# A change to a kernel

A Trainium2 kernel in Tile for eight cores. Each change is traced through the code before it is run; then its result is given, and at the end why.

## The inputs

From the reference program:

~~~python
D_MODEL = 1024
BATCH = 1
SEQ = 2048
DEPTH = 1
N_META = 16
EPS = 1e-6
A_HEADS = 4
A_DK = 128
A_DV = 128
A_CONV = 4
A_CHUNK = 64
A_WK = A_HEADS * A_DK
A_WV = A_HEADS * A_DV
B_HEADS = 4
B_DK = 128
B_DV = 128
B_CHUNK = 16
B_WK = B_HEADS * B_DK
B_WV = B_HEADS * B_DV
PROJ_SPLITS = (A_WK, A_WK, A_WV, A_HEADS, A_HEADS, A_WV, B_WK, B_WK, B_WV, B_WV, D_MODEL, D_MODEL)
PROJ_WIDTH = sum(PROJ_SPLITS)
kernel_name = 'hybrid_gdn_hgrn2_gated_merge'
_first_inputs = setup_float32
_narrow_inputs = setup_float32
~~~

The reference program's inputs, by name, type and shape, before any split over the cores:

~~~text
x: bfloat16 [1, 2048, 1024]
meta_tokens: bfloat16 [16, 1024]
norm_w: bfloat16 [1, 1024]
w_in: bfloat16 [1, 1024, 6152]
conv_w: bfloat16 [1, 4, 1536]
a_log: bfloat16 [1, 4]
dt_bias: bfloat16 [1, 4]
gnorm_a: bfloat16 [1, 128]
gnorm_b: bfloat16 [1, 128]
hgrn_lower_bounds: bfloat16 [1, 512]
w_branch_a: bfloat16 [1, 512, 1024]
w_branch_b: bfloat16 [1, 512, 1024]
w_out: bfloat16 [1, 1024, 1024]
final_norm_w: bfloat16 [1024]
~~~

## The kernel

This version passes the check below.

~~~python
import numpy as np
import ml_dtypes
from concourse import mybir
import concourse.bass as bass
BF = mybir.dt.bfloat16
F32 = mybir.dt.float32
U16 = mybir.dt.uint16
ACT = mybir.ActivationFunctionType
OP = mybir.AluOpType
GROUPS = [list(range(8))]
def input_shard_spec():
    return {}
def _tables():
    p = np.arange(128)
    r, c = p[:, None], p[None, :]
    blk = (r // 32 == c // 32) & (r % 32 < 16) & (c % 32 < 16)
    sel = np.zeros((128, 4))
    for h in range(4):
        sel[32 * h : 32 * h + 16, h] = 1
    cols = [r == c, r <= c, r > c, (r <= c) & blk, (r > c) & blk, np.ones((128, 128)), sel]
    um, lm = [], []
    for s in (2, 4, 8, 16, 32, 64, 128):
        m = (r // s == c // s) & (r % s < s // 2) & (c % s >= s // 2)
        um.append(m)
        lm.append(m.T)
    cat = lambda l: np.concatenate([np.asarray(x, np.float32) for x in l], axis=1).astype(ml_dtypes.bfloat16)
    selm = np.zeros((8, 35, 152), np.float32)
    for q in range(8):
        for m in range(16):
            selm[q, m, 132 + m] = 1
            for h in range(4):
                selm[q, m, 32 * h + m] = 1
        for j in range(3):
            selm[q, 13 + j if q == 0 else 32 + j, 149 + j] = 1
    return cat(cols), cat(um + lm), selm.astype(ml_dtypes.bfloat16)
def kernel(tc, ins, outs):
    nc = tc.nc
    V, S, G, T, SY = nc.vector, nc.scalar, nc.gpsimd, nc.tensor, nc.sync
    cbf, msk, selm = _tables()
    cbf_d = nc.inline_tensor(cbf, name="ctab")
    msk_d = nc.inline_tensor(msk, name="mtab")
    selm_d = nc.inline_tensor(selm, name="selm")
    x_d = ins["x"][0]
    out_d = outs[0][0]
    def bc(ap, shape):
        return ap.to_broadcast(shape)
    with (
        tc.sbuf_pool(name="per", bufs=1) as per,
        tc.sbuf_pool(name="wp", bufs=8) as wp,
        tc.sbuf_pool(name="tp", bufs=2) as tp,
        tc.psum_pool(name="pp", bufs=3) as pp,
        tc.psum_pool(name="sp", bufs=4) as sp,
        tc.psum_pool(name="mp", bufs=1) as mp,
    ):
        cnt = [0, "ld"]
        def stage(n):
            cnt[1] = n
        NB = {"h2": 3, "f4": 2, "h1": 3, "f2": 4, "tmp4": 2, "sf": 2, "st": 2, "lf": 2}
        def T_(shape, dt=BF, pool=per, tag=None):
            cnt[0] += 1
            n = f"{cnt[1]}_{cnt[0]}"
            if tag in NB:
                return pool.tile(shape, dt, name=n, tag=tag, bufs=NB[tag])
            if tag:
                return pool.tile(shape, dt, name=n, tag=tag)
            return pool.tile(shape, dt, name=n)
        def big():
            return T_([128, 512], F32, sp, "sc")
        ph = {"set": None, "bar": None, "cur": []}
        NOSYNC = mybir.DependencyInfo(mybir.DependencyClass.NoSync, mybir.DependencyReason.DATA)
        LE, SG, SI = "natural_log_exp_and_others", "sigmoid_and_others", "silu_and_others"
        def act(st, *args, **kw):
            if ph["set"] != st:
                bar = S.preload_act_table_set(st)
                for i in ph["cur"]:
                    tc.add_manual_dep(bar.ins, i.ins.name, NOSYNC, reason="table set")
                ph.update(set=st, bar=bar, cur=[])
            i = S.activation(*args, **kw)
            tc.add_manual_dep(i.ins, ph["bar"].ins.name, NOSYNC, reason="table set")
            ph["cur"].append(i)
            return i
        WU = T_([128, 512], BF, per, "A3")
        G.memset(WU[:], 1.0)
        pw = T_([128, 512], F32, mp, "mp")
        for i in range(14):
            T.matmul(pw[:], lhsT=WU[:, 0:128], rhs=WU[:], start=True, stop=True)
        AUX = T_([35, 1024], BF, per, "A8")
        V.memset(AUX[:], 0.0)
        X = T_([128, 2, 1024])
        pid = nc.sync.partition_id()
        SY.dma_start(out=X[:], in_=x_d[bass.ds(pid * 256, 256), :].rearrange("(a p) d -> p a d", p=128))
        SY.dma_start(out=AUX[32:35, :], in_=x_d[bass.ds(((pid + 7) & 7) * 256 + 253, 3), :])
        SELM = T_([35, 152])
        SY.dma_start(out=SELM[:], in_=selm_d[bass.ds(pid, 1), :, :].rearrange("o r c -> (o r) c"))
        C = T_([128, cbf.shape[1]])
        S.dma_start(out=C[:], in_=cbf_d[:, :])
        SV = T_([58, 128])
        S.dma_start(out=SV[48:56, :], in_=ins["norm_w"][0].rearrange("(j p) -> j p", p=128))
        S.dma_start(out=AUX[0:16, :], in_=ins["meta_tokens"][:, :])
        G.dma_start(out=SV[0:48, :], in_=ins["conv_w"][0].rearrange("t (j p) -> (t j) p", p=128))
        G.dma_start(out=SV[56:57, :], in_=ins["gnorm_a"][:, :])
        G.dma_start(out=SV[57:58, :], in_=ins["gnorm_b"][:, :])
        WAB = T_([128, 8, 8])
        wv = ins["w_in"][0].rearrange("(k p) c -> p k c", p=128)
        G.dma_start(out=WAB[:], in_=wv[:, :, 1536:1544])
        ALDT = T_([128, 2, 4])
        G.dma_start(out=ALDT[:, 0, :], in_=ins["a_log"][0].partition_broadcast(128))
        G.dma_start(out=ALDT[:, 1, :], in_=ins["dt_bias"][0].partition_broadcast(128))
        def wload(c0):
            w = T_([128, 8, 512], BF, wp, "w")
            SY.dma_start(out=w[:], in_=wv[:, :, c0 : c0 + 512])
            return w
        Wk = wload(512)
        Wf = wload(2568)
        MK = T_([128, msk.shape[1]])
        SY.dma_start(out=MK[:], in_=msk_d[:, :])
        Wv = wload(1024)
        Wq = wload(0)
        Wbq = wload(2056)
        Wi = wload(3080)
        Wz = wload(1544)
        Wg = wload(3592)
        Wga = [wload(4104), wload(4616)]
        Wgb = [wload(5128), wload(5640)]
        def bload(name):
            w = T_([128, 4, 1024], BF, wp, "w")
            SY.dma_start(out=w[:], in_=ins[name][0].rearrange("(k p) c -> p k c", p=128))
            return w
        WBA, WBB = bload("w_branch_a"), bload("w_branch_b")
        WO = []
        for n in range(2):
            w = T_([128, 8, 512], BF, wp, "w")
            SY.dma_start(out=w[:], in_=ins["w_out"][0].rearrange("(k p) c -> p k c", p=128)[:, :, 512 * n : 512 * n + 512])
            WO.append(w)
        FNW = T_([128, 1024])
        G.dma_start(out=FNW[:], in_=ins["final_norm_w"][:].partition_broadcast(128))
        IDN, MLE, MGT, MLEB, MGTB, ONES = (C[:, 128 * i : 128 * i + 128] for i in range(6))
        SEL = C[:, 768:772]
        UM = [MK[:, 128 * i : 128 * i + 128] for i in range(7)]
        LM = [MK[:, 896 + 128 * i : 1024 + 128 * i] for i in range(7)]
        CV = T_([128, 4], F32)
        V.memset(CV[:, 0:1], 1e-6)
        V.memset(CV[:, 1:2], 128e-12)
        V.memset(CV[:, 2:3], 128e-6)
        V.memset(CV[:, 3:4], 1.0)
        SELF = T_([128, 4], F32)
        G.tensor_copy(SELF[:], SEL)
        EPS, EPSA, EPSB, ONE1 = (CV[:, i : i + 1] for i in range(4))
        stage("norm")
        SS = T_([128, 3], F32)
        V.memset(SS[:], 0.0)
        junk = T_([128, 1024], BF, tp, "h2")
        act(LE, junk[:], X[:, 0, :], ACT.Square, accum_out=SS[:, 0:1])
        junk2 = T_([128, 1024], BF, tp, "h2")
        V.scalar_tensor_tensor(junk2[:], X[:, 1, :], 1.0, X[:, 1, :], OP.mult, OP.mult, accum_out=SS[:, 1:2])
        junk3 = T_([128, 1024], BF, tp, "h2")
        act(LE, junk3[0:35, :], AUX[:, :], ACT.Square, accum_out=SS[0:35, 2:3])
        RL = T_([128, 3], F32)
        act(LE, RL[:], SS[:], ACT.Ln, bias=EPS, scale=1.0 / 1024)
        RS = T_([128, 3], F32)
        act(LE, RS[:], RL[:], ACT.Exp, scale=-0.5)
        DG = T_([128, 2, 128])
        for a in range(2):
            V.tensor_scalar(DG[:, a, :], IDN, RS[:, a : a + 1], None, OP.mult)
        SELS = T_([35, 152])
        V.tensor_scalar(SELS[:], SELM[:], RS[0:35, 2:3], None, OP.mult)
        pv = T_([128, 1024], BF, sp, "sc")
        T.transpose(pv[:, 0:58], SV[:, :], IDN[0:58, 0:58])
        SVT = T_([128, 58], F32)
        V.tensor_copy(SVT[:], pv[:, 0:58])
        CW = lambda t, j: SVT[:, 12 * t + j : 12 * t + j + 1]
        NW = lambda k: SVT[:, 48 + k : 49 + k]
        GNA, GNB = SVT[:, 56:57], SVT[:, 57:58]
        XA = T_([128, 8, 408], BF, per, "A11")
        for k in range(8):
            pa = T_([128, 512], F32, sp, "sc")
            T.matmul(pa[:, 0:152], lhsT=AUX[:, 128 * k : 128 * k + 128], rhs=SELS[:, :], start=True, stop=True)
            for a in range(2):
                T.matmul(pa[:, 152 + 128 * a : 280 + 128 * a], lhsT=X[:, a, 128 * k : 128 * k + 128], rhs=DG[:, a, :], start=True, stop=True)
            if k % 2:
                S.activation(XA[:, k, :], pa[:, 0:408], ACT.Copy, scale=NW(k))
            else:
                V.tensor_scalar(XA[:, k, :], pa[:, 0:408], NW(k), None, OP.mult)
        XM = XA[:, :, 0:128]
        XT = XA[:, :, 128:408]
        def projT(w, c, off=24):
            n = 280 - off
            ps = T_([128, 512], F32, pp, "pp")
            for k in range(8):
                T.matmul(ps[:, 0:n], lhsT=w[:, k, 128 * c : 128 * c + 128], rhs=XT[:, k, off:280], start=k == 0, stop=k == 7)
            return ps
        stage("ab")
        pab = T_([128, 512], F32, mp, "mp")
        for i in range(3):
            for k in range(8):
                lt = XM[:, k, :] if i == 2 else XT[:, k, 24 + 128 * i : 152 + 128 * i]
                T.matmul(pab[:, 8 * i : 8 * i + 8], lhsT=lt, rhs=WAB[:, k, :], start=k == 0, stop=k == 7)
        pab3 = pab[:, 0:24].rearrange("p (i c) -> p i c", i=3)
        Y = T_([128, 3, 8], F32)
        V.tensor_scalar(Y[:, :, 0:4], pab3[:, :, 0:4], -1.0, None, OP.mult)
        V.tensor_tensor(Y[:, :, 4:8], pab3[:, :, 4:8], bc(ALDT[:, 1, :].unsqueeze(1), [128, 3, 4]), OP.add)
        YA = T_([128, 3, 8], F32)
        V.scalar_tensor_tensor(YA[:], Y[:], -1.0, Y[:], OP.mult, OP.max)
        act(LE, YA[:], YA[:], ACT.Exp, scale=-1.0)
        act(LE, YA[:], YA[:], ACT.Ln, bias=ONE1)
        SPL = T_([128, 3, 8], F32)
        V.scalar_tensor_tensor(SPL[:], Y[:], 0.0, YA[:], OP.max, OP.add)
        EA = T_([128, 4], F32)
        act(LE, EA[:], ALDT[:, 0, :], ACT.Exp)
        BE = T_([128, 3, 4], F32)
        act(LE, BE[:], SPL[:, :, 0:4], ACT.Exp, scale=-1.0)
        GG = T_([128, 3, 4], F32)
        V.scalar_tensor_tensor(GG[:], SPL[:, :, 4:8], -1.0, bc(EA[:].unsqueeze(1), [128, 3, 4]), OP.mult, OP.mult)
        g9 = T_([128, 9], F32)
        b9 = T_([128, 9], F32)
        for dst, src in ((g9, GG), (b9, BE)):
            V.tensor_copy(dst[:, 0:8].rearrange("p (h a) -> p a h", a=2), src[:, 0:2, :])
            tmp = T_([128, 4], F32, tp, "tmp4")
            V.tensor_tensor(tmp[:], src[:, 2, :], SEL, OP.mult)
            V.reduce_sum(dst[:, 8:9], tmp[:], axis=mybir.AxisListType.X)
        ghi = T_([128, 9])
        V.tensor_copy(ghi[:], g9[:])
        glo = T_([128, 9])
        V.tensor_tensor(glo[:], g9[:], ghi[:], OP.subtract)
        GL = T_([128, 2, 9, 128], BF, per, "A2")
        for i, gs in enumerate((ghi, glo)):
            for ch in range(9):
                V.tensor_scalar(GL[:, i, ch, :], MLEB if ch == 8 else MLE, gs[:, ch : ch + 1], None, OP.mult)
        stage("convk")
        SQ = {n: T_([128, 4, 276], BF, per, "SQ" + n) for n in "qkv"}
        DCW = T_([128, 4096], BF, per, "A9")[:].rearrange("p (i h t c) -> p i h t c", i=2, h=4, t=4)
        def conv_pe(n, w, base, i):
            for h in range(4):
                n0 = 20 * i
                ps = projT(w, h, n0)
                pb = T_([128, 280], BF, tp, "pb")
                S.copy(pb[:, n0:280], ps[:, 0 : 280 - n0])
                pc = T_([128, 512], F32, pp, "pp")
                for t in range(4):
                    T.matmul(pc[:, n0:276], lhsT=DCW[:, i, h, t, :], rhs=pb[:, 1 + n0 + t : 277 + t], start=t == 0, stop=t == 3)
                act(SI, SQ[n][:, h, n0:276], pc[:, n0:276], ACT.Silu)
        def conv_proj(n, w, base):
            for h in range(4):
                ps = projT(w, h, 0)
                j = base + h
                acc = T_([128, 512], F32, tp, "f2")[:, 0:276]
                S.activation(acc, ps[:, 4:280], ACT.Copy, scale=CW(3, j))
                for t in (2, 1, 0):
                    V.scalar_tensor_tensor(acc, ps[:, 1 + t : 277 + t], CW(t, j), acc, OP.mult, OP.add)
                act(SI, SQ[n][:, h, :], acc, ACT.Silu)
        conv_proj("k", Wk, 4)
        for i, base in enumerate((8, 0)):
            for h in range(4):
                for t in range(4):
                    G.tensor_scalar(DCW[:, i, h, t, :], IDN, CW(t, base + h), None, OP.mult)
        KM = T_([128, 4, 32])
        V.memset(KM[:], 0.0)
        V.tensor_copy(KM[:, :, 0:16], SQ["k"][:, :, 0:16])
        stage("knorm")
        KR = SQ["k"][:, :, 20:276]
        K2 = T_([128, 4, 256], BF, per, "A3")
        for h in range(4):
            V.tensor_tensor(K2[:, h, :], KR[:, h, :], KR[:, h, :], OP.mult)
        KM2 = T_([128, 128])
        KMf = KM[:].rearrange("p h t -> p (h t)")
        V.tensor_tensor(KM2[:], KMf, KMf, OP.mult)
        pn = T_([128, 512], F32, mp, "mp")
        for ch in range(8):
            h, a = divmod(ch, 2)
            T.matmul(pn[:, ch : ch + 1], lhsT=K2[:, h, 128 * a : 128 * a + 128], rhs=ONES[:, 0:1], start=True, stop=True)
        T.matmul(pn[:, 8:9], lhsT=KM2[:], rhs=ONES[:, 0:1], start=True, stop=True)
        LNK = T_([128, 9], F32)
        act(LE, LNK[:], pn[:, 0:9], ACT.Ln, bias=EPS)
        RN = T_([128, 9], F32)
        act(LE, RN[:], LNK[:], ACT.Exp, scale=-0.5)
        IRN = T_([128, 9], F32)
        act(LE, IRN[:], LNK[:], ACT.Exp, scale=0.5)
        RNB = T_([128, 9], F32)
        V.tensor_tensor(RNB[:], RN[:], b9[:], OP.mult)
        CC = T_([128, 9], F32)
        V.tensor_tensor(CC[:], RNB[:], RN[:], OP.mult)
        CCN = T_([128, 9], F32)
        V.tensor_scalar(CCN[:], CC[:], -1.0, None, OP.mult)
        def KTc(ch):
            if ch == 8:
                return KMf
            h, a = divmod(ch, 2)
            return SQ["k"][:, h, 20 + 128 * a : 148 + 128 * a]
        def QTc(ch):
            h, a = divmod(ch, 2)
            return SQ["q"][:, h, 20 + 128 * a : 148 + 128 * a]
        stage("decay")
        DT = T_([128, 9, 128], BF, per, "A4")
        EGB = T_([128, 8, 128], BF, per, "A5")
        for q in range(3):
            n = 1 if q == 2 else 4
            ps = big()
            for i in range(2):
                T.matmul(ps[:, 0 : 128 * n], lhsT=MGTB if q == 2 else MGT, rhs=GL[:, i, 4 * q : 4 * q + n, :].rearrange("p c i -> p (c i)"), start=i == 0, stop=i == 1)
            act(LE, DT[:, 4 * q : 4 * q + n, :].rearrange("p c i -> p (c i)"), ps[:, 0 : 128 * n], ACT.Exp)
        for q in range(2):
            ps = big()
            for i in range(2):
                T.matmul(ps[:], lhsT=ONES, rhs=GL[:, i, 4 * q : 4 * q + 4, :].rearrange("p c i -> p (c i)"), start=i == 0, stop=i == 1)
            act(LE, EGB[:, 4 * q : 4 * q + 4, :].rearrange("p c i -> p (c i)"), ps[:], ACT.Exp)
        pst = T_([128, 512], F32, mp, "mp")
        for ci, (m, mb) in enumerate(((MLE, MLEB), (MGT, MGTB), (ONES, None))):
            for i, gs in enumerate((ghi, glo)):
                T.matmul(pst[:, 9 * ci : 9 * ci + 8], lhsT=m, rhs=gs[:, 0:8], start=i == 0, stop=i == 1)
            if mb is not None:
                for i, gs in enumerate((ghi, glo)):
                    T.matmul(pst[:, 9 * ci + 8 : 9 * ci + 9], lhsT=mb, rhs=gs[:, 8:9], start=i == 0, stop=i == 1)
        EC = T_([128, 26], F32)
        act(LE, EC[:], pst[:, 0:26], ACT.Exp)
        EGLE, EGGT, EGT = EC[:, 0:9], EC[:, 9:18], EC[:, 18:26]
        DTC = T_([128, 9, 128])
        G.tensor_tensor(DTC[:], DT[:], bc(MLE.unsqueeze(1), [128, 9, 128]), OP.mult)
        KGT = T_([128, 9], F32)
        V.tensor_tensor(KGT[:], RN[:], EGGT, OP.mult)
        stage("Bf")
        FS = T_([128, 4, 276], F32, per, "A6")
        KA = T_([128, 4, 276])
        for h in range(4):
            ps = projT(Wf, h, 0)
            act(SG, FS[:, h, :], ps[:, 4:280], ACT.Sigmoid)
            act(SG, KA[:, h, :], ps[:, 4:280], ACT.Sigmoid, scale=-1.0)
        stage("Bq")
        QB = T_([128, 4, 256])
        for h in range(4):
            ps = projT(Wbq, h)
            act(SI, QB[:, h, :], ps[:, 0:256], ACT.Silu)
        stage("U")
        U = T_([128, 9, 128])
        L = T_([128, 9, 128])
        X0 = T_([128, 9, 128])
        X1 = T_([128, 9, 128])
        for t in (X0, X1):
            G.tensor_copy(t[:], bc(IDN.unsqueeze(1), [128, 9, 128]))
        NG = [4, 4, 1]
        for q in range(3):
            n = NG[q]
            ps = big()
            for i in range(n):
                ch = 4 * q + i
                T.matmul(ps[:, 128 * i : 128 * i + 128], lhsT=KTc(ch), rhs=KTc(ch), start=True, stop=True)
                V.scalar_tensor_tensor(U[:, ch, :], ps[:, 128 * i : 128 * i + 128], CCN[:, ch : ch + 1], DT[:, ch, :], OP.mult, OP.mult)
            pl = T_([128, 1024], BF, sp, "sc")
            for i in range(n):
                T.transpose(pl[:, 128 * i : 128 * i + 128], U[:, 4 * q + i, :], IDN)
            S.copy(L[:, 4 * q : 4 * q + n, :].rearrange("p c i -> p (c i)"), pl[:, 0 : 128 * n])
        stage("inv")
        def um(m, n):
            return bc(m.bitcast(U16).unsqueeze(1), [128, n, 128])
        def half(t, hh, second):
            v = t.rearrange("p c (b s) -> p c b s", s=2 * hh)
            return v[:, :, :, hh : 2 * hh] if second else v[:, :, :, 0:hh]
        def halfm(m, n, hh, second):
            v = m.bitcast(U16).rearrange("p (b s) -> p b s", s=2 * hh)
            v = v[:, :, hh : 2 * hh] if second else v[:, :, 0:hh]
            return bc(v.unsqueeze(1), [128, n, 64 // hh, hh])
        def ph4(ps, n, hh):
            return ps[:, 0 : 64 * n].rearrange("p (c b s) -> p c b s", c=n, s=hh)
        YS = T_([128, 9, 128])
        G.memset(YS[:], 0.0)
        GR = [(0, 4), (4, 5)]
        for c0, n in GR:
            sl = slice(c0, c0 + n)
            V.copy_predicated(half(X0[:, sl, :], 1, True), halfm(UM[0], n, 1, True), half(U[:, sl, :], 1, True))
            V.copy_predicated(half(X1[:, sl, :], 1, False), halfm(LM[0], n, 1, False), half(L[:, sl, :], 1, False))
        for lv in range(1, 6):
            hh = 1 << lv
            for c0, n in GR:
                if lv > 3:
                    n = 4
                sl = slice(c0, c0 + n)
                ps = big()
                for i in range(n):
                    T.matmul(ps[:, 64 * i : 64 * i + 64], lhsT=L[:, c0 + i, :], rhs=half(X0[:, c0 + i : c0 + i + 1, :], hh, True), start=True, stop=True)
                S.copy(half(YS[:, sl, :], hh, True), ph4(ps, n, hh))
                pz = big()
                for i in range(n):
                    T.matmul(pz[:, 64 * i : 64 * i + 64], lhsT=X1[:, c0 + i, :], rhs=half(YS[:, c0 + i : c0 + i + 1, :], hh, True), start=True, stop=True)
                pzt = big()
                for i in range(n):
                    T.matmul(pzt[:, 64 * i : 64 * i + 64], lhsT=YS[:, c0 + i, :], rhs=half(X1[:, c0 + i : c0 + i + 1, :], hh, False), start=True, stop=True)
                V.copy_predicated(half(X0[:, sl, :], hh, True), halfm(UM[lv], n, hh, True), ph4(pz, n, hh))
                V.copy_predicated(half(X1[:, sl, :], hh, False), halfm(LM[lv], n, hh, False), ph4(pzt, n, hh))
        for c0 in (0, 4):
            ps = big()
            for i in range(4):
                T.matmul(ps[0:64, 64 * i : 64 * i + 64], lhsT=L[64:128, c0 + i, 0:64], rhs=X0[64:128, c0 + i, 64:128], start=True, stop=True)
            ys = T_([64, 4, 64], BF, tp, "ys")
            S.copy(ys[:].rearrange("p c i -> p (c i)"), ps[0:64, 0:256])
            pz = big()
            for i in range(4):
                T.matmul(pz[0:64, 64 * i : 64 * i + 64], lhsT=X1[0:64, c0 + i, 0:64], rhs=ys[:, i, :], start=True, stop=True)
            V.tensor_copy(X0[0:64, c0 : c0 + 4, 64:128], pz[0:64, 0:256].rearrange("p (c i) -> p c i", c=4))
        stage("ktok")
        VK = T_([128, 9, 256], BF, per, "A10")
        AK = T_([128, 9, 256])
        pk = T_([128, 1024], BF, sp, "sc")
        for ch in range(8):
            T.transpose(pk[:, 128 * ch : 128 * ch + 128], KTc(ch), IDN)
        pk3 = pk[:].rearrange("p (c i) -> p c i", c=8)
        V.scalar_tensor_tensor(VK[:, 0:8, 128:256], pk3, -1.0, bc(EGLE[:, 0:8].unsqueeze(2), [128, 8, 128]), OP.mult, OP.mult)
        for ch in range(8):
            S.activation(AK[:, ch, 128:256], pk3[:, ch, :], ACT.Copy, scale=KGT[:, ch : ch + 1])
        pk = T_([128, 1024], BF, sp, "sc")
        T.transpose(pk[:, 0:128], KMf, IDN)
        V.tensor_scalar(VK[:, 8, 128:256], pk[:, 0:128], EGLE[:, 8:9], None, OP.mult)
        V.tensor_scalar(AK[:, 8, 128:256], pk[:, 0:128], KGT[:, 8:9], None, OP.mult)
        stage("Bsc")
        def real(t):
            return t[:, :, 20:276]
        QK = T_([128, 4, 256], BF, per, "A7")
        G.tensor_tensor(QK[:], QB[:], real(KA), OP.mult)
        pd = T_([128, 512], F32, mp, "mp")
        for ch in range(8):
            h, a = divmod(ch, 2)
            T.matmul(pd[:, ch : ch + 1], lhsT=QK[:, h, 128 * a : 128 * a + 128], rhs=ONES[:, 0:1], start=True, stop=True)
        PD = T_([128, 8], F32)
        V.tensor_copy(PD[:], pd[:, 0:8])
        SCT = T_([128, 8, 128])
        for ch in range(8):
            V.tensor_scalar(SCT[:, ch, :], IDN, PD[:, ch : ch + 1], None, OP.mult)
        QC = QB
        V.tensor_tensor(QC[:], QB[:], real(FS), OP.mult)
        FB = real(FS)
        FM = FS[:, :, 0:16]
        for lv in range(7):
            hh = 1 << lv
            nb = 256 // (2 * hh)
            ps = big()
            ka = lambda ch: KA[:, ch // 2, 20 + 128 * (ch % 2) : 148 + 128 * (ch % 2)]
            qc = lambda ch: QC[:, ch // 2, 128 * (ch % 2) : 128 + 128 * (ch % 2)]
            if lv == 6:
                for ch in range(8):
                    T.matmul(ps[0:64, 64 * ch : 64 * ch + 64], lhsT=ka(ch)[:, 0:64], rhs=qc(ch)[:, 64:128], start=True, stop=True)
                S.copy(SCT[0:64, :, 64:128], ps[0:64, :].rearrange("p (c i) -> p c i", c=8))
            else:
                for ch in range(8):
                    T.matmul(ps[:, 64 * ch : 64 * ch + 64], lhsT=ka(ch), rhs=half(qc(ch).unsqueeze(1), hh, True), start=True, stop=True)
                V.copy_predicated(half(SCT[:], hh, True), halfm(UM[lv], 8, hh, True), ph4(ps, 8, hh))
            k4 = real(KA).rearrange("p h (b s) -> p h b s", s=2 * hh)
            q4 = QC[:].rearrange("p h (b s) -> p h b s", s=2 * hh)
            f4 = FB.rearrange("p h (b s) -> p h b s", s=2)
            for h in range(4):
                G.tensor_tensor(k4[:, h, :, 0:hh], k4[:, h, :, 0:hh], bc(f4[:, h, :, 1:2], [128, nb, hh]), OP.mult)
                V.tensor_tensor(q4[:, h, :, hh : 2 * hh], q4[:, h, :, hh : 2 * hh], bc(f4[:, h, :, 0:1], [128, nb, hh]), OP.mult)
            fn = T_([128, 4, nb], F32)
            V.tensor_tensor(fn[:], f4[:, :, :, 0], f4[:, :, :, 1], OP.mult)
            FB = fn[:]
            if lv < 4:
                m4 = KA[:, :, 0:16].rearrange("p h (b s) -> p h b s", s=2 * hh)
                g4 = FM.rearrange("p h (b s) -> p h b s", s=2)
                for h in range(4):
                    G.tensor_tensor(m4[:, h, :, 0:hh], m4[:, h, :, 0:hh], bc(g4[:, h, :, 1:2], [128, 8 // hh, hh]), OP.mult)
                if lv < 3:
                    gn = T_([128, 4, 8 // hh], F32)
                    G.tensor_tensor(gn[:], g4[:, :, :, 0], g4[:, :, :, 1], OP.mult)
                    FM = gn[:]
        DC = FB.rearrange("p h a -> p (h a)")
        KBM = T_([128, 4, 32])
        G.memset(KBM[:], 0.0)
        G.tensor_copy(KBM[:, :, 0:16], KA[:, :, 0:16])
        stage("convv")
        conv_pe("v", Wv, 8, 0)
        stage("vtok")
        VM = T_([128, 4, 32])
        V.memset(VM[:], 0.0)
        G.tensor_copy(VM[:, :, 0:16], SQ["v"][:, :, 0:16])
        pk = T_([128, 1024], BF, sp, "sc")
        for ch in range(8):
            h, a = divmod(ch, 2)
            T.transpose(pk[:, 128 * ch : 128 * ch + 128], SQ["v"][:, h, 20 + 128 * a : 148 + 128 * a], IDN)
        pk3 = pk[:].rearrange("p (c i) -> p c i", c=8)
        for ch in range(8):
            S.activation(VK[:, ch, 0:128], pk3[:, ch, :], ACT.Copy, scale=IRN[:, ch : ch + 1])
        pk = T_([128, 1024], BF, sp, "sc")
        T.transpose(pk[:, 0:128], VM[:].rearrange("p h t -> p (h t)"), IDN)
        V.tensor_scalar(VK[:, 8, 0:128], pk[:, 0:128], IRN[:, 8:9], None, OP.mult)
        stage("convq")
        conv_pe("q", Wq, 0, 1)
        stage("qe")
        QE = T_([128, 8, 256], BF, per, "A7")
        G.tensor_tensor(QE[:, :, 0:128].rearrange("p (h a) i -> p h a i", a=2), SQ["q"][:, :, 20:276].rearrange("p h (a i) -> p h a i", a=2), EGB[:].rearrange("p (h a) i -> p h a i", a=2), OP.mult)
        for ch in range(8):
            V.tensor_scalar(QE[:, ch, 128:256], IDN, EGT[:, ch : ch + 1], None, OP.mult)
        Q2 = T_([128, 4, 256])
        S.activation(Q2[:], SQ["q"][:, :, 20:276], ACT.Square, scale=float(np.sqrt(128e-6)))
        stage("uw")
        UW = T_([128, 9, 256], BF, per, "A1")
        for c0 in (8, 0, 2, 4, 6):
            n = 1 if c0 == 8 else 2
            ps = big()
            for i in range(n):
                ch = c0 + i
                T.matmul(ps[:, 256 * i : 256 * i + 256], lhsT=X0[:, ch, :], rhs=VK[:, ch, :], start=True, stop=True)
            for i in range(n):
                o, src = UW[:, c0 + i, :], ps[:, 256 * i : 256 * i + 256]
                if i:
                    S.activation(o, src, ACT.Copy, scale=RNB[:, c0 + i : c0 + i + 1])
                else:
                    V.tensor_scalar(o, src, RNB[:, c0 + i : c0 + i + 1], None, OP.mult)
        stage("scA")
        for q in range(2):
            ps = big()
            for i in range(4):
                ch = 4 * q + i
                T.matmul(ps[:, 128 * i : 128 * i + 128], lhsT=KTc(ch), rhs=QTc(ch), start=True, stop=True)
                V.scalar_tensor_tensor(AK[:, ch, 0:128], ps[:, 128 * i : 128 * i + 128], RN[:, ch : ch + 1], DTC[:, ch, :], OP.mult, OP.mult)
        stage("PM")
        PM = T_([128, 8, 256], BF, per, "A2")
        for c0 in range(0, 8, 2):
            ps = big()
            for i in range(2):
                T.matmul(ps[:, 256 * i : 256 * i + 256], lhsT=UW[:, c0 + i, 128:256], rhs=AK[:, c0 + i, :], start=True, stop=c0 % 4 == 0)
                if c0 % 4:
                    T.matmul(ps[:, 256 * i : 256 * i + 256], lhsT=IDN, rhs=QE[:, c0 + i, :], start=False, stop=True)
            if c0 % 4:
                S.copy(PM[:, c0 : c0 + 2, :].rearrange("p c i -> p (c i)"), ps[:])
            else:
                V.tensor_tensor(PM[:, c0 : c0 + 2, :].rearrange("p c i -> p (c i)"), QE[:, c0 : c0 + 2, :].rearrange("p c i -> p (c i)"), ps[:], OP.add)
        stage("BM")
        BA = T_([128, 8, 128], BF, per, "A3")
        M1 = T_([128, 4, 128])
        for h in range(4):
            ps = big()
            for a in range(2):
                ch = 2 * h + a
                n = 256 if a == 0 else 128
                T.matmul(ps[:, 256 * a : 256 * a + n], lhsT=AK[:, ch, 128:256], rhs=UW[:, ch, 0:n], start=True, stop=True)
            S.copy(BA[:, 2 * h : 2 * h + 2, :], ps[:].rearrange("p (a x) -> p a x", a=2)[:, :, 0:128])
            V.tensor_tensor(M1[:, h, :], QE[:, 2 * h, 128:256], ps[:, 128:256], OP.add)
        PAY = T_([128, 4096], BF, per, "A9")[:, 0:3072].rearrange("p (h x) -> p h x", h=8)
        ps = big()
        for h in range(4):
            km = T_([128, 128], BF, tp, "km")
            V.tensor_scalar(km[:], AK[:, 8, 128:256], SELF[:, h : h + 1], None, OP.mult)
            T.matmul(ps[:, 128 * h : 128 * h + 128], lhsT=km[:], rhs=UW[:, 8, 0:128], start=True, stop=True)
        S.copy(PAY[:, 0:4, 256:384], ps[:].rearrange("p (h x) -> p h x", h=4))
        ps = big()
        for h in range(4):
            T.matmul(ps[:, 128 * h : 128 * h + 128], lhsT=M1[:, h, :], rhs=PM[:, 2 * h + 1, 128:256], start=True, stop=True)
        S.copy(PAY[:, 0:4, 0:128], ps[:].rearrange("p (h x) -> p h x", h=4))
        ps = big()
        for h in range(4):
            T.matmul(ps[:, 128 * h : 128 * h + 128], lhsT=PM[:, 2 * h + 1, 128:256], rhs=BA[:, 2 * h, :], start=True, stop=True)
        V.tensor_tensor(PAY[:, 0:4, 128:256], BA[:].rearrange("p (h a) x -> p h a x", a=2)[:, :, 1, :], ps[:].rearrange("p (h x) -> p h x", h=4), OP.add)
        stage("Bv")
        VB = T_([128, 2, 512])
        for a in range(2):
            ps = T_([128, 512], F32, pp, "pp")
            for k in range(8):
                T.matmul(ps[:], lhsT=XT[:, k, 24 + 128 * a : 152 + 128 * a], rhs=Wi[:, k, :], start=k == 0, stop=k == 7)
            S.copy(VB[:, a, :], ps[:])
        VBM = T_([128, 512])
        ps = T_([128, 512], F32, pp, "pp")
        for k in range(8):
            T.matmul(ps[:], lhsT=XM[:, k, :], rhs=Wi[:, k, :], start=k == 0, stop=k == 7)
        S.copy(VBM[:], ps[:])
        stage("Bst")
        KTB = T_([128, 9, 128], BF, per, "A8")
        pk = T_([128, 1024], BF, sp, "sc")
        for ch in range(8):
            h, a = divmod(ch, 2)
            T.transpose(pk[:, 128 * ch : 128 * ch + 128], KA[:, h, 20 + 128 * a : 148 + 128 * a], IDN)
        S.copy(KTB[:, 0:8, :].rearrange("p c i -> p (c i)"), pk[:])
        pk = T_([128, 1024], BF, sp, "sc")
        T.transpose(pk[:, 0:128], KBM[:].rearrange("p h t -> p (h t)"), IDN)
        S.copy(KTB[:, 8, :], pk[:, 0:128])
        BB = T_([128, 8, 128])
        for q in range(2):
            ps = big()
            for i in range(4):
                ch = 4 * q + i
                h, a = divmod(ch, 2)
                T.matmul(ps[:, 128 * i : 128 * i + 128], lhsT=KTB[:, ch, :], rhs=VB[:, a, 128 * h : 128 * h + 128], start=True, stop=True)
            S.copy(BB[:, 4 * q : 4 * q + 4, :].rearrange("p c i -> p (c i)"), ps[:])
        ps = big()
        for h in range(4):
            km = T_([128, 128], BF, tp, "km")
            V.tensor_scalar(km[:], KTB[:, 8, :], SELF[:, h : h + 1], None, OP.mult)
            T.matmul(ps[:, 128 * h : 128 * h + 128], lhsT=km[:], rhs=VBM[:, 128 * h : 128 * h + 128], start=True, stop=True)
        S.copy(PAY[:, 4:8, 256:384], ps[:].rearrange("p (h x) -> p h x", h=4))
        DS = T_([128, 4], F32)
        dc2 = DC.rearrange("p (h a) -> p h a", a=2)
        V.tensor_tensor(DS[:], dc2[:, :, 0], dc2[:, :, 1], OP.mult)
        for h in range(4):
            V.tensor_scalar(PAY[:, 4 + h, 0:128], IDN, DS[:, h : h + 1], None, OP.mult)
            V.scalar_tensor_tensor(PAY[:, 4 + h, 128:256], BB[:, 2 * h, :], DC[:, 2 * h + 1 : 2 * h + 2], BB[:, 2 * h + 1, :], OP.mult, OP.add)
        stage("xch")
        RCV = T_([128, 8, 384], BF, per, "A6")
        with tc.collective(replica_groups=GROUPS, shared_outs=[RCV[:]], sems=1) as cc:
            (recv,) = cc.sems
            inc = cc.remote_dma_broadcast_einops(RCV[:], PAY[:], remote_sem=recv, rearrange="R p S f -> S p R f")
            cc.wait_inc(recv, inc, acquire=[RCV[:]])
        CH = T_([128, 8, 128], BF, per, "SQv")
        V.tensor_copy(CH[:, 0, :], RCV[:, 0, 256:384])
        for c in range(7):
            ps = T_([128, 512], F32, mp, "mp")
            T.matmul(ps[:, 0:128], lhsT=RCV[:, c, 0:128], rhs=CH[:, c, :], start=True, stop=True)
            V.tensor_tensor(CH[:, c + 1, :], RCV[:, c, 128:256], ps[:, 0:128], OP.add)
        SIN = T_([128, 8, 128], BF, per, "A5")
        with tc.collective(replica_groups=GROUPS, shared_outs=[SIN[:]], sems=1) as cc:
            (recv,) = cc.sems
            inc = cc.remote_dma_broadcast_einops(SIN[:], CH[:], remote_sem=recv, rearrange="R p S f -> S p R f")
            cc.wait_inc(recv, inc, acquire=[SIN[:]])
        stage("gate")
        ZG = T_([128, 8, 256])
        for i, w in enumerate((Wz, Wg)):
            for h in range(4):
                ps = projT(w, h)
                act(SI, ZG[:, 4 * i + h, :], ps[:, 0:256], ACT.Silu)
        GT = T_([128, 16, 256])
        for i, w in enumerate(Wga + Wgb):
            for h in range(4):
                ps = projT(w, h)
                act(SI, GT[:, 4 * i + h, :], ps[:, 0:256], ACT.Tanh, scale=0.5)
        stage("s1")
        S1 = T_([128, 8, 128], BF, per, "A4")
        ps = big()
        for h in range(4):
            T.matmul(ps[:, 128 * h : 128 * h + 128], lhsT=PM[:, 2 * h, 128:256], rhs=SIN[:, h, :], start=True, stop=True)
        V.tensor_tensor(S1[:, 0:4, :], BA[:].rearrange("p (h a) x -> p h a x", a=2)[:, :, 0, :], ps[:].rearrange("p (h x) -> p h x", h=4), OP.add)
        for h in range(4):
            V.scalar_tensor_tensor(S1[:, 4 + h, :], SIN[:, 4 + h, :], DC[:, 2 * h : 2 * h + 1], BB[:, 2 * h, :], OP.mult, OP.add)
        OINV = T_([128, 128])
        V.memset(OINV[:], 1.0 / 128)
        MIX = T_([128, 8, 256], BF, per, "A6")
        OB = T_([128, 2, 1024], BF, per, "A7")
        YT = T_([128, 8, 256])
        stage("o")
        for br in range(2):
            for a in range(2):
                ps = big()
                for h in range(4):
                    st = (SIN if a == 0 else S1)[:, 4 * br + h, :]
                    ch = 2 * h + a
                    o = ps[:, 128 * h : 128 * h + 128]
                    if br == 0:
                        T.matmul(o, lhsT=UW[:, ch, 0:128], rhs=AK[:, ch, 0:128], start=True, stop=False)
                        T.matmul(o, lhsT=st, rhs=PM[:, ch, 0:128], start=False, stop=True)
                    else:
                        T.matmul(o, lhsT=VB[:, a, 128 * h : 128 * h + 128], rhs=SCT[:, ch, :], start=True, stop=False)
                        T.matmul(o, lhsT=st, rhs=QC[:, h, 128 * a : 128 * a + 128], start=False, stop=True)
                o2 = T_([128, 512], BF, tp, "h1")
                S.activation(o2[:], ps[:], ACT.Square)
                pq = big()
                T.matmul(pq[:], lhsT=OINV[:], rhs=o2[:], start=True, stop=br == 1)
                if br == 0:
                    T.matmul(pq[:], lhsT=ONES, rhs=Q2[:, :, 128 * a : 128 * a + 128], start=False, stop=True)
                rr = T_([128, 512], F32, tp, "f2")
                act(LE, rr[:], pq[:], ACT.Ln, bias=EPSA if br == 0 else EPSB)
                act(LE, rr[:], rr[:], ACT.Exp, scale=-0.5)
                zr = T_([128, 4, 128], F32, tp, "f2")
                (V if a == 0 else G).tensor_tensor(zr[:], rr[:].rearrange("p (h t) -> p h t", h=4), ZG[:, 4 * br : 4 * br + 4, 128 * a : 128 * a + 128], OP.mult)
                V.scalar_tensor_tensor(YT[:, 4 * br : 4 * br + 4, 128 * a : 128 * a + 128], ps[:].rearrange("p (h t) -> p h t", h=4), (GNA, GNB)[br], zr[:], OP.mult, OP.mult)
        stage("br")
        TA = T_([128, 8, 256], BF, per, "A11")
        for br, w in ((0, WBA), (1, WBB)):
            for g in range(4):
                pz = T_([128, 512], F32, pp, "pp")
                for i in range(2):
                    d = 2 * g + i
                    for h in range(4):
                        T.matmul(pz[:, 256 * i : 256 * i + 256], lhsT=w[:, h, 128 * d : 128 * d + 128], rhs=YT[:, 4 * br + h, :], start=h == 0, stop=h == 3)
                gt = GT[:, 8 * br + 2 * g : 8 * br + 2 * g + 2, :]
                z3 = pz[:].rearrange("p (d t) -> p d t", d=2)
                if br == 0:
                    V.scalar_tensor_tensor(TA[:, 2 * g : 2 * g + 2, :], gt, 1.0, z3, OP.add, OP.mult)
                else:
                    tb = T_([128, 2, 256], BF, tp, "h1")
                    V.scalar_tensor_tensor(tb[:], gt, 1.0, z3, OP.add, OP.mult)
                    V.tensor_tensor(MIX[:, 2 * g : 2 * g + 2, :], TA[:, 2 * g : 2 * g + 2, :], tb[:], OP.add)
        for a in range(2):
            stage("wo")
            HR = T_([128, 1024], F32, per, ("A10", "A9")[a])
            sf = T_([128, 2], F32, tp, "sf")
            for n in range(2):
                ps = T_([128, 512], F32, pp, "pp")
                for k in range(8):
                    T.matmul(ps[:], lhsT=MIX[:, k, 128 * a : 128 * a + 128], rhs=WO[n][:, k, :], start=k == 0, stop=k == 7)
                V.scalar_tensor_tensor(HR[:, 512 * n : 512 * n + 512], ps[:], 0.5, X[:, a, 512 * n : 512 * n + 512], OP.mult, OP.add)
                jk = T_([128, 1024], BF, tp, "h2")
                S.activation(jk[:, 0:512], HR[:, 512 * n : 512 * n + 512], ACT.Square, accum_out=sf[:, n : n + 1])
            st_ = T_([128, 1], F32, tp, "st")
            V.tensor_tensor(st_[:], sf[:, 0:1], sf[:, 1:2], OP.add)
            act(LE, st_[:], st_[:], ACT.Ln, bias=EPS, scale=1.0 / 1024)
            act(LE, st_[:], st_[:], ACT.Exp, scale=-0.5)
            V.scalar_tensor_tensor(OB[:, a, :], HR[:], st_[:], FNW[:], OP.mult, OP.mult)
            stage("out")
            for n in range(2):
                EV = T_([128, 8, 512], BF, wp, "w")
                with tc.collective(replica_groups=GROUPS, shared_outs=[EV[:]], sems=1) as cc:
                    (recv,) = cc.sems
                    inc = cc.remote_dma_broadcast_einops(EV[:], OB[:, a, 512 * n : 512 * n + 512], remote_sem=recv, repeat="R p f -> S p R f")
                    cc.wait_inc(recv, inc, acquire=[EV[:]])
                SY.dma_start(out=out_d.rearrange("(r a p) f -> a p r f", r=8, a=2)[a][:, :, 512 * n : 512 * n + 512], in_=EV[:])
~~~

## The check

Each version is built for the chip and then run in the instruction-level simulator with its race detector on. The run must end, and the outputs must be finite and agree with the reference within bounds. A version can fail by a data race, a semaphore race, a deadlock, NaN or inf, wrong values, a read of memory that it has not written, or a refusal by the build. The simulator fills memory that was never written with NaN and refuses most reads of bytes that still belong to an earlier tile. Tile gives a tile its slot at its first write; tiles of one tag take their slots in the order in which the code first writes them, while other ready work may be reordered; a deadlock over slots is found when the kernel is built.

## Change 1, to the kernel above

~~~diff
--- before.py
+++ after.py
@@ -2,6 +2,7 @@
 import ml_dtypes
 from concourse import mybir
 import concourse.bass as bass
+from concourse.replica_groups import CoreAddress, get_dma_mask_from_physical, logical_to_physical_core_id
 BF = mybir.dt.bfloat16
 F32 = mybir.dt.float32
 U16 = mybir.dt.uint16
@@ -82,7 +83,7 @@
         WU = T_([128, 512], BF, per, "A3")
         G.memset(WU[:], 1.0)
         pw = T_([128, 512], F32, mp, "mp")
-        for i in range(14):
+        for i in range(18):
             T.matmul(pw[:], lhsT=WU[:, 0:128], rhs=WU[:], start=True, stop=True)
         AUX = T_([35, 1024], BF, per, "A8")
         V.memset(AUX[:], 0.0)
@@ -158,7 +159,7 @@
         RL = T_([128, 3], F32)
         act(LE, RL[:], SS[:], ACT.Ln, bias=EPS, scale=1.0 / 1024)
         RS = T_([128, 3], F32)
-        act(LE, RS[:], RL[:], ACT.Exp, scale=-0.5)
+        rs_i = act(LE, RS[:], RL[:], ACT.Exp, scale=-0.5)
         DG = T_([128, 2, 128])
         for a in range(2):
             V.tensor_scalar(DG[:, a, :], IDN, RS[:, a : a + 1], None, OP.mult)
@@ -183,11 +184,13 @@
                 V.tensor_scalar(XA[:, k, :], pa[:, 0:408], NW(k), None, OP.mult)
         XM = XA[:, :, 0:128]
         XT = XA[:, :, 128:408]
-        def projT(w, c, off=24):
+        def projT(w, c, off=24, after=None):
             n = 280 - off
             ps = T_([128, 512], F32, pp, "pp")
             for k in range(8):
-                T.matmul(ps[:, 0:n], lhsT=w[:, k, 128 * c : 128 * c + 128], rhs=XT[:, k, off:280], start=k == 0, stop=k == 7)
+                m = T.matmul(ps[:, 0:n], lhsT=w[:, k, 128 * c : 128 * c + 128], rhs=XT[:, k, off:280], start=k == 0, stop=k == 7)
+                if k == 0 and after is not None:
+                    tc.add_manual_dep(m.ins, after.ins.name, NOSYNC, reason="order")
             return ps
         stage("ab")
         pab = T_([128, 512], F32, mp, "mp")
@@ -206,7 +209,7 @@
         SPL = T_([128, 3, 8], F32)
         V.scalar_tensor_tensor(SPL[:], Y[:], 0.0, YA[:], OP.max, OP.add)
         EA = T_([128, 4], F32)
-        act(LE, EA[:], ALDT[:, 0, :], ACT.Exp)
+        tc.add_manual_dep(act(LE, EA[:], ALDT[:, 0, :], ACT.Exp).ins, rs_i.ins.name, NOSYNC, reason="order")
         BE = T_([128, 3, 4], F32)
         act(LE, BE[:], SPL[:, :, 0:4], ACT.Exp, scale=-1.0)
         GG = T_([128, 3, 4], F32)
@@ -597,9 +600,10 @@
             cc.wait_inc(recv, inc, acquire=[RCV[:]])
         CH = T_([128, 8, 128], BF, per, "SQv")
         V.tensor_copy(CH[:, 0, :], RCV[:, 0, 256:384])
+        chain = []
         for c in range(7):
             ps = T_([128, 512], F32, mp, "mp")
-            T.matmul(ps[:, 0:128], lhsT=RCV[:, c, 0:128], rhs=CH[:, c, :], start=True, stop=True)
+            chain.append(T.matmul(ps[:, 0:128], lhsT=RCV[:, c, 0:128], rhs=CH[:, c, :], start=True, stop=True))
             V.tensor_tensor(CH[:, c + 1, :], RCV[:, c, 128:256], ps[:, 0:128], OP.add)
         SIN = T_([128, 8, 128], BF, per, "A5")
         with tc.collective(replica_groups=GROUPS, shared_outs=[SIN[:]], sems=1) as cc:
@@ -615,7 +619,8 @@
         GT = T_([128, 16, 256])
         for i, w in enumerate(Wga + Wgb):
             for h in range(4):
-                ps = projT(w, h)
+                g = 4 * i + h
+                ps = projT(w, h, 24, chain[g - 1] if 1 <= g <= 7 else None)
                 act(SI, GT[:, 4 * i + h, :], ps[:, 0:256], ACT.Tanh, scale=0.5)
         stage("s1")
         S1 = T_([128, 8, 128], BF, per, "A4")
@@ -689,11 +694,24 @@
             act(LE, st_[:], st_[:], ACT.Ln, bias=EPS, scale=1.0 / 1024)
             act(LE, st_[:], st_[:], ACT.Exp, scale=-0.5)
             V.scalar_tensor_tensor(OB[:, a, :], HR[:], st_[:], FNW[:], OP.mult, OP.mult)
-            stage("out")
-            for n in range(2):
-                EV = T_([128, 8, 512], BF, wp, "w")
-                with tc.collective(replica_groups=GROUPS, shared_outs=[EV[:]], sems=1) as cc:
-                    (recv,) = cc.sems
-                    inc = cc.remote_dma_broadcast_einops(EV[:], OB[:, a, 512 * n : 512 * n + 512], remote_sem=recv, repeat="R p f -> S p R f")
-                    cc.wait_inc(recv, inc, acquire=[EV[:]])
-                SY.dma_start(out=out_d.rearrange("(r a p) f -> a p r f", r=8, a=2)[a][:, :, 512 * n : 512 * n + 512], in_=EV[:])
+        stage("out")
+        EV = [[T_([128, 8, 512], BF, wp, "w") for n in range(2)] for a in range(2)]
+        ov = out_d.rearrange("(r a p) f -> a p r f", r=8, a=2)
+        with tc.collective(replica_groups=GROUPS, shared_outs=[EV[a][n][:] for a in range(2) for n in range(2)], sems=4) as cc:
+            for a in range(2):
+                for arm in tc.SwitchCoreId([mybir.EngineType.Pool, mybir.EngineType.SP], n=128):
+                    me = arm.logical % 8
+                    phys = lambda r: logical_to_physical_core_id(arm.logical - me + r, 0)
+                    mask = lambda r: get_dma_mask_from_physical(phys(r), phys(0))
+                    dst = CoreAddress.from_physical(phys(0))
+                    if me == 0 and a == 0:
+                        cc.wait_entry_barrier(synchronizes=[])
+                    for n in range(2):
+                        if me:
+                            cc.remote_dma(EV[a][n][:, me, :], OB[:, a, 512 * n : 512 * n + 512], remote_sem=cc.sems[2 * a + n], pid=dst.pnc, routing_id=dst.rid, dma_engine_mask=mask(me))
+                        else:
+                            cc.wait_inc(cc.sems[2 * a + n], sum(bin(mask(r)).count("1") for r in range(1, 8)), acquire=[EV[a][n][:]])
+                    if me == 0:
+                        SY.dma_start(out=ov[a][:, 0, :], in_=OB[:, a, :])
+                        for n in range(2):
+                            SY.dma_start(out=ov[a][:, 1:8, 512 * n : 512 * n + 512], in_=EV[a][n][:, 1:8, :])
~~~

### Trace

1. Hunks in order.
 - The import adds `CoreAddress`, `get_dma_mask_from_physical` and `logical_to_physical_core_id`.
 - The warm-up loop goes from 14 to 18 matmuls into `pw` (tag "mp", 512 fp32).
 - The `RS` activation is kept as `rs_i`.
 - `projT` gains `after`, which puts a NoSync edge on its k == 0 matmul.
 - `EA`'s Exp gets a NoSync edge to `rs_i`.
 - The seven `CH` chain matmuls are collected in `chain`.
 - Gate projections g = 1..7 take `chain[g - 1]`.
 - The output stage moves behind both `a` trips. It becomes one collective with four `EV` tiles (tag "w"), four semaphores, a core switch, point-to-point remote DMAs to core 0 of each group of eight, and output stores on core 0 only.

2. Warm-up. Each matmul has `start=True, stop=True` and N = 512 fp32, which is 2048 bytes or one bank. The operand `WU` was written by `G.memset`. Nothing reads `pw`, and the next "mp" tile, `pab`, waits for its release as before. Four more trips overwrite the same bank from the same queue. No value changes.

3. Edge direction. In `act`, `tc.add_manual_dep(bar.ins, i.ins.name, ...)` makes the new table load follow the older activations in `cur`, so the first argument is the later instruction. In `tc.add_manual_dep(act(LE, EA...).ins, rs_i.ins.name, ...)`, `EA` therefore follows `rs_i`. Both run on ScalarE in set LE, and `rs_i` is traced earlier. Could `rs_i` need `EA`? Its inputs are `RL`, from `SS`, `X` and `AUX`, none of which comes from `EA`. The edge points backward in the code and only restricts order. `act` returns `i`, so `.ins` exists.

4. `projT(..., after)`. The default None leaves the conv, `Bf`, `Bq` and `ZG` calls alone. For the gate loop, `GT` projection i = 0, h = 0 gives g = 0 and None. At i = 0, h = 1, g = 1 and `chain[0]`. At i = 1, h = 0, g = 4 and `chain[3]`. At i = 1, h = 3, g = 7 and `chain[6]`, the last of seven entries. At g = 8..15 it is None. No index leaves 0..6. Reusing the name `g` here does not disturb the later `for g in range(4)`, which assigns its own.

5. Does that edge close a cycle? `chain[c]` needs `RCV[:, c, 0:128]`, from the first exchange of `PAY`, and `CH[:, c, :]`, from the preceding vector add (for c = 0, from the `V.tensor_copy` of `RCV`). `PAY` depends on nothing in the gate stage. Slots remain. "pp" has three, and the gate tile for g = 1 is first written after `chain[0]`. Every earlier "pp" user precedes the gate tiles in code and is evacuated by an ACT or vector instruction that needs no chain result beyond the same exchange. The chain's own tile is in "mp" with one buffer, released by the `CH` add, which reads only `RCV` and that tile. No gate result feeds the chain.

6. Weight slots against the same edge. "w" has eight slots. The first eight tiles are Wk, Wf, Wv, Wq, Wbq, Wi, Wz, Wg. The next eight are four gate weights, WBA, WBB and two WO. The WO loads need late early-weight slots such as Wz and Wg, which are released by `ZG` projections carrying no edge. So the loads on SP do not wait for the chain. The later gate weights are held longer, which delays `EV` alone. The cycle question closes.

7. `EV` slots. Four tiles, the 17th to 20th of "w", need four free slots. The readers of Wga and Wgb finish in the gate stage, and WBA and WBB are read in "br". At the end only WO is certainly live, so six slots can be free. Previously the four collectives each took one; now four are held together, and four fit. The size is unchanged at 8 × 512 × 2 = 8192 bytes per partition per tile.

8. Shapes of the send. For a = 0, n = 0, me = 1: the destination `EV[0][0][:, 1, :]` is [128, 512] and the source `OB[:, 0, 0:512]` is [128, 512]. The last is a = 1, n = 1, me = 7: `EV[1][1][:, 7, :]` from `OB[:, 1, 512:1024]`. Each (a, n, me) has its own bytes, so seven senders into one tile do not overlap. `OB` is written by VectorE in both `a` trips before this code, and no later line rewrites it.

9. Is slice 0 of `EV` read unwritten on core 0? The reads are `EV[a][n][:, 1:8, :]`, seven slices, all sent by me = 1..7. Rows of r = 0 come from `ov[a][:, 0, :]` out of `OB[:, a, :]`, [128, 1024] on both sides. With rows (r a p), r = 0 is the core's own 256 rows, matching `X` loaded at `pid * 256` with "(a p)". The stores to `ov[a][:, 1:8, ...]` and `ov[a][:, 0, :]` are disjoint and together cover 2 × 128 × 8 rows by 1024 columns.

10. Semaphores. `cc.sems[2 * a + n]` yields 0, 1, 2, 3, one per tile. Core 0 waits once on each for the popcounts summed over r = 1..7. Can the wait be met early? If each transfer raises one per engine in its mask, the threshold equals the whole total, so every engine of every sender must have posted. The Trainium skill's DMA page says only the full count means the data landed, and warns about two in-flight DMAs sharing a count with a partial threshold. Here there is no intermediate threshold. That `remote_dma` increments by the popcount is not visible in the printed lines. The sender's `mask(me)` and the receiver's `mask(r)` call the same function with the same `phys(0)`, so the two sides agree. `arm.logical - me` is the group base, so all of `phys` stays inside one chip's eight cores.

11. Entry order. Could a sender write core 0's `EV` while that slot still holds a weight? The collective lists all four tiles in `shared_outs`, and its ready signals guard the remote writes. Core 0 never sends, so it takes `cc.wait_entry_barrier(synchronizes=[])` explicitly, once, in the a = 0 arm. The senders' own barrier wait must come inside `remote_dma`; that body is not printed. The printed lines show a balanced protocol: every core passes the barrier by sending or by the explicit call.

12. Stores after waits. `SY.dma_start(... in_=EV[a][n][:, 1:8, :])` follows `cc.wait_inc(..., acquire=[EV[a][n][:]])`, so Tile orders the read behind the acquire. The switch names Pool and SP, and the stores are on SP. The core-0 wait for a = 0 depends on peers' a = 0 sends, which precede their a = 1 sends, so no mutual wait arises. Cores 1..7 wait for no data.

13. Outputs on cores 1..7. Previously each core stored all 2048 rows; now `if me == 0:` gates every store. Would the check read another core's copy? The printed check names outputs without naming cores. If it reads all eight, the unwritten ones come back NaN. No printed line settles it.

14. Transposing DMAs beside remote writes, which the Trainium skill's hang page warns of, do not occur: no load here uses the DMA transpose. All transposes are on TensorE.

15. Weighing. The ordering edges are acyclic, the indices stay in range, and the gather's bytes, thresholds and coverage agree. The remaining risks are cores 1..7 leaving their output unwritten and the unseen body of `remote_dma`. The riskiest new access is core 0's read of `EV[a][n][:, 1:8, :]`, closed by `cc.wait_inc(..., acquire=[EV[a][n][:]])` with the full total. The forecast is a pass, with unwritten output on other cores as the leading alternative.

Verdict before the run: it passes the check (chance of passing: 70 in 100).

### Result

The version passed the check.

## Why change 1 passed

A near version read memory that it had not written, or went out of bounds:

~~~text
concourse.bass_interp.WorkerFailure: Worker process crashed during simulation: 2 (exit code 1), 4 (exit code 1), 5 (exit code 1), 6 (exit code 1), 7 (exit code 1)
Worker 2 raised RuntimeError: Attempt to read data for sbuf tensor out_342_1955 (id: 171) accessed memory that's potentially conflicting with
- ld_19_173 (line 66, id: 23)
(The other workers' errors are in this exception's `raised`, and on stderr.)
~~~

From that version to this one:

~~~diff
--- before.py
+++ after.py
@@ -700,5 +700,5 @@
         with tc.collective(replica_groups=GROUPS, shared_outs=[EV[a][n][:] for a in range(2) for n in range(2)], sems=4) as cc:
             for a in range(2):
-                for arm in tc.SwitchCoreId([mybir.EngineType.Pool], n=128):
+                for arm in tc.SwitchCoreId([mybir.EngineType.Pool, mybir.EngineType.SP], n=128):
                     me = arm.logical % 8
                     phys = lambda r: logical_to_physical_core_id(arm.logical - me + r, 0)
@@ -712,6 +712,6 @@
                         else:
                             cc.wait_inc(cc.sems[2 * a + n], sum(bin(mask(r)).count("1") for r in range(1, 8)), acquire=[EV[a][n][:]])
-        for a in range(2):
-            SY.dma_start(out=ov[a][:, 0, :], in_=OB[:, a, :])
-            for n in range(2):
-                SY.dma_start(out=ov[a][:, 1:8, 512 * n : 512 * n + 512], in_=EV[a][n][:, 1:8, :])
+                    if me == 0:
+                        SY.dma_start(out=ov[a][:, 0, :], in_=OB[:, a, :])
+                        for n in range(2):
+                            SY.dma_start(out=ov[a][:, 1:8, 512 * n : 512 * n + 512], in_=EV[a][n][:, 1:8, :])
~~~

The easiest place to break was the read of `EV[a][n][:, 1:8, :]` by the output stores. Only core 0 receives those slices: senders address `dst`, built from `phys(0)`, and only the `me == 0` arm declares the counts with `cc.wait_inc(..., acquire=[EV[a][n][:]])`. That call holds no engine; it makes this core's later reads of `EV` wait for the count.

The line that keeps it right is the second `if me == 0:`, with both `SY.dma_start` stores inside the arm, and SP added to the `SwitchCoreId` list for them. The stores run only where the data arrives, and in the arm that announced the count.

The near version had the stores after the switch, on every core. Workers 2, 4, 5, 6 and 7 crashed. Worker 2 reports a read of `out_342_1955` conflicting with `ld_19_173`: an `EV` tile, the only kind made under the stage name "out", whose bytes on that core still belonged to a "w" weight load (`ld_19` is the first `Wga` tile by the counter in `T_`), since no peer writes `EV` there. A read after the join waits for the largest count that any arm announced, and the join pads the other arms up to it, so these stores ran instead of hanging. Core 0 is not in the list; neither are cores 2 and 7, so the list alone does not single it out. That refusal is the checker's rule about earlier tiles' bytes.

The pass also shows that output stored by core 0 alone satisfies the check.

On a chip. No chip run of this version is shown, and a pass in the simulator leaves that open.

The trace in hindsight. The forecast was right. Steps 8 to 12 decided it: senders, slices 1 to 7, the acquire and the stores in the core-0 arm. False: step 10, "Core 0 waits once on each". `cc.wait_inc` executes nothing there; it declares the count, and the later reads and writes of `EV` on core 0 wait for it. Step 12's "The core-0 wait for a = 0" is the same slip. Steps 10 and 11 rested on the unprinted body of `remote_dma`, and step 13 left the other cores' output open; the run settles those doubts for the simulator. Step 12's order holds through the acquire, not through a blocking wait. Step 15's ranked alternative, a failure from unwritten output on cores 1..7, did not occur.

To carry over. When a broadcast becomes a gather to one core, check that every read of the receive buffer sits in the arm of the core that receives it and declares `wait_inc`, because elsewhere the slot still holds the earlier tile.
